# A change to a kernel

A Trainium2 kernel in raw Bass. Each change is traced through the code before it is run; then its result is given, and at the end why.

## The inputs

From the reference program:

~~~python
D_MODEL = 2048
BATCH = 1
SEQ = 256
DEPTH = 2
DEC_BATCH = 8
DEC_SEQ = 8
PAST_LEN = 2048
PAGE_SIZE = 128
M_HEADS = 8
M_DQK = D_MODEL // (2 * M_HEADS)
M_DV = D_MODEL // M_HEADS
M_CHUNK = 64
GATE_CAP = 15.0
H_DK = 128
H_HEADS = D_MODEL // H_DK
H_DV = D_MODEL // H_HEADS
H_FDIM = H_HEADS * H_DK
H_CHUNK = 32
FF_DIM = -(-8 * D_MODEL // (3 * 256)) * 256
N_MLSTM = (DEPTH + 1) // 2
N_HGRN = DEPTH // 2
M_IN = 2 * M_HEADS * M_DQK + 2 * M_HEADS * M_DV + 2 * M_HEADS
H_IN = 2 * H_FDIM + 2 * H_HEADS * H_DV
EPS = 1e-6
kernel_name = 'hybrid_mlstm_hgrn2_step'
_drawn_inputs = setup_inputs
def setup_inputs(seed: int = 0) -> dict:
    key = jax.random.key(seed)
    ks = jax.random.split(key, 24)
    nrm = jax.random.normal
    f32 = jnp.float32
    return {
        'x_prompt': nrm(ks[0], (BATCH, SEQ, D_MODEL), f32),
        'x_sample': nrm(ks[1], (DEC_BATCH, DEC_SEQ, D_MODEL), f32),
        'state_mlstm_C': 0.5 * nrm(ks[2], (N_MLSTM, DEC_BATCH, M_HEADS, M_DQK, M_DV), f32),
        'state_mlstm_n': jnp.abs(nrm(ks[3], (N_MLSTM, DEC_BATCH, M_HEADS, M_DQK), f32)),
        'state_mlstm_m': nrm(ks[4], (N_MLSTM, DEC_BATCH, M_HEADS), f32),
        'state_hgrn_S': 0.5 * nrm(ks[5], (N_HGRN, DEC_BATCH, H_HEADS, H_DK, H_DV), f32),
        'norm_mix_g': 1.0 + 0.02 * nrm(ks[6], (DEPTH, D_MODEL), f32),
        'norm_ffn_g': 1.0 + 0.02 * nrm(ks[7], (DEPTH, D_MODEL), f32),
        'norm_final_g': 1.0 + 0.02 * nrm(ks[8], (D_MODEL,), f32),
        'mlstm_w_in': nrm(ks[9], (N_MLSTM, D_MODEL, M_IN), f32) * D_MODEL ** -0.5,
        'mlstm_b_gates': jnp.concatenate([0.1 * nrm(ks[10], (N_MLSTM, M_HEADS), f32),
                                          3.0 + 3.0 * jax.random.uniform(ks[11], (N_MLSTM, M_HEADS), f32)], axis=-1),
        'mlstm_head_norm_g': 1.0 + 0.02 * nrm(ks[12], (N_MLSTM, M_HEADS * M_DV), f32),
        'mlstm_w_out': nrm(ks[13], (N_MLSTM, M_HEADS * M_DV, D_MODEL), f32) * (M_HEADS * M_DV) ** -0.5,
        'hgrn_w_in': nrm(ks[14], (N_HGRN, D_MODEL, H_IN), f32) * D_MODEL ** -0.5,
        'hgrn_lower_bounds': 0.1 * nrm(ks[15], (DEPTH, H_FDIM), f32),
        'hgrn_g_norm_g': 1.0 + 0.02 * nrm(ks[16], (N_HGRN, H_HEADS * H_DV), f32),
        'hgrn_w_out': nrm(ks[17], (N_HGRN, H_HEADS * H_DV, D_MODEL), f32) * (H_HEADS * H_DV) ** -0.5,
        'ffn_w_up': nrm(ks[18], (DEPTH, D_MODEL, 2 * FF_DIM), f32) * D_MODEL ** -0.5,
        'ffn_w_down': nrm(ks[19], (DEPTH, FF_DIM, D_MODEL), f32) * FF_DIM ** -0.5,
    }
def setup_inputs(seed=0):
    import zlib
    import numpy as np
    out = dict(_drawn_inputs(seed))
    spreads = {}
    factors = {'norm_final_g': 8.181,
     'mlstm_head_norm_g': 3.888,
     'hgrn_g_norm_g': 21.439,
     'norm_ffn_g': 2.93}
    for name, (base, spread) in spreads.items():
        noise = np.random.default_rng([zlib.crc32(name.encode()), seed]).standard_normal(out[name].shape)
        drawn = base * np.exp(spread * noise) if base else spread * noise
        out[name] = __import__('jax').numpy.asarray(drawn.astype(out[name].dtype))
    for name, factor in factors.items():
        out[name] = (out[name] * factor).astype(out[name].dtype)
    return out
~~~

## The kernel

This version passes the check below. Parts that the changes do not touch are left out, as marked.

~~~python
from contextlib import ExitStack
import concourse.bass as bass
from concourse import mybir
P = 128
D = 2048
KT = D // P
TP = 256
NB, TB = 8, 8
TS = NB * TB
T = TP + TS
ROW_GROUPS = 4
TW = T + TS
MH, MDV = 8, 256
# ... lines 14 to 21 left out
FAR = 1e30
# ... lines 23 to 28 left out
class Phase:
    def __init__(self, name, base, iters, per, k, ring, raw_before, weights, rows, columns, banks=2):
        self.name, self.base, self.iters, self.per, self.k = name, base, iters, per, k
        self.ring, self.raw_before, self.weights, self.rows, self.columns = ring, raw_before, weights, rows, columns
# ... lines 33 to 45 left out
class FirstTiles(Phase):
    ORDER = (0, 1, 2, 3, 4, 5, (0, 1), (2, 3), 6, 7)
    def __init__(self, name, base, raw_before, weights):
        super().__init__(name, base, 1, len(self.ORDER), KT, 3, raw_before, weights, weights.rearrange("(k p) m -> p k m", p=P), None)
    def small(self, s):
        return isinstance(self.ORDER[s], tuple)
# ... lines 52 to 63 left out
def plan(w_m_in, w_m_out, w_h_in, w_h_out, w_up, w_down):
    phases, raw = [], [0, 0, 0, 0]
    def add(name, iters, per, k, weights, row0, columns, ring=4, banks=2):
        rows = weights.rearrange("(k p) m -> p k m", p=P)[:, row0:row0 + k, :]
        base = phases[-1].end if phases else 0
        phases.append(Phase(name, base, iters, per, k, ring, list(raw), weights, rows, columns, banks))
        for slot in range(ring):
            raw[slot] += iters * per // ring
    def project(name, weights):
        base = phases[-1].end
        phases.append(FirstTiles(name + "_first", base, list(raw), weights))
        for s in range(phases[-1].per):
            raw[phases[-1].slot(s)] += 1
        add(name, 2, 4, KT, weights, 0, [((8 + s) * P, 4 * P) for s in range(4)])
        phases[-1].first_tile = 8
    def ffn(layer):
        for g, (first, n) in enumerate(GROUPS):
# ... lines 81 to 83 left out
    q, k, v, o = 0, MH * P, 2 * MH * P, 2 * MH * P + MH * MDV
    add("m_in", MH, 6, KT, w_m_in, 0,
        [(k, P), (v, MDV), (v + P, MDV), (q, P), (o, MDV), (o + P, MDV)], ring=3)
# ... lines 87 to 92 left out
def need(engine, semaphore, value):
    if not isinstance(value, int) or value > 0:
        engine.wait_ge(semaphore, value)
def trunk(nc, x_prompt, x_sample, C_in, n_in, m_in, S_in, norm_mix_g, norm_ffn_g, norm_final_g,
# ... lines 97 to 102 left out
    with ExitStack() as ctx:
        ctx.enter_context(nc.allow_non_contiguous_dma(reason="64 stabilisers and 16 biases, one word each"))
        def sb(name, shape, dt=F32):
            return ctx.enter_context(nc.sbuf_tensor(name, shape, dt))
        def sem(name):
            return ctx.enter_context(nc.semaphore(name))
# ... lines 109 to 112 left out
        g_lo = sb("g_lo", [P, KT, T], F32R)
# ... lines 114 to 117 left out
        ones = sb("ones", [P, P])
        tree_mask = sb("tree_mask", [P, len(LEVELS), 3 * 32], I8)
        own_group = sb("own_group", [P, ROW_GROUPS, 32], I8)
        seq_mask = sb("seq_mask", [P, NB])
        half_mask = sb("half_mask", [P, 2])
# ... lines 123 to 129 left out
        eps_col = sb("eps_col", [P, 1])
        n_cols = sb("n_cols", [P, NB, MH])
        n_new = sb("n_new", [P, (NB + 1) * MH])
        gate_cols = sb("gate_cols", [P, 3, 3, MH])
        spread = sb("spread", [P, NB + TS])
        gate_bias = sb("gate_bias", [40, 2])
        m0 = sb("m0", [MH, NB])
# ... lines 137 to 142 stand in the diff
                self.at = at
            def __call__(self, *shape, parts=P):
                n = 1
                for d in shape:
                    n *= d
                assert self.at + n <= ARENA, (self.at, n)
                v = arena[0:parts, self.at:self.at + n]
                self.at += n
# ... lines 151 to 153 left out
        def group(g):
            return slice(32 * g, 32 * g + 32)
# ... lines 156 to 161 left out
        def packed(v):
            return v.rearrange("p (g w) -> p g w", g=4)
# ... lines 164 to 168 left out
        NROWS = T + NB + TS + TW
        R_DECAY, R_INTER, R_EM = T, T + NB, T + NB + TS
        top = Carve(ARENA - (TP + P + TS))
        penal = top(TP + P + TS)
        n_stage = penal[0:(NB + 1) * MH, 0:P]
        rows_main = g_hi[:, KT - 2:, :].rearrange("p a t -> p (a t)")[:, 0:R_EM]
        head_rows = g_lo[:, KT - 2, 0:P]
        carve = Carve()
        x_tok = carve(3, D)
        vec_rows = carve(P, parts=7 * KT)
        bound_rows = carve(P, parts=2 * KT)
        n_rows = carve(P, parts=TS)
# ... lines 181 to 185 left out
        sq_diag = square.rearrange("p a t -> p (a t)")[:, 0:TP + TS]
        tree = carve(len(LEVELS), P)
        row_pick, wg = carve(40), carve(KT, 2 * MH)
        assert carve.at <= ARENA - (TP + P + TS)
        gate_parts = sumsq
        carve = Carve()
        carve.at = 2 * TW + 2 * TW + 2 * T
        z_gate, t_gate, row_b = carve(T), carve(T), carve(T)
        row_a, row_w = carve(TW), carve(TW)
        sum_restart, max_restart = carve(T), carve(T)
        rows8 = carve(NROWS, parts=MH)
        carve = Carve()
# ... lines 198 to 206 stand in the diff
        n_kept, n_head = carve(NB), carve(NB)
# ... lines 208 to 214 stand in the diff
        q_far = carve(SEG)
        at_q1 = carve.at - SEG - T + P
        q_across = arena[:, at_q1:at_q1 + 2 * (T - P)].rearrange("p (a s) -> p a s", a=2)[:, :, 0:SEG]
        hk, k0, hi_T = (carve(TW) for _ in range(3))
        k_exp = h_logf
        at_pairs = carve.at
        pairs = [carve(level_width(l)) for l in LEVELS]
# ... lines 222 to 228 left out
        S = carve(NB, P)
# ... lines 230 to 235 left out
        assert after_levels.at <= at_pairs + sum(level_width(l) for l in LEVELS)
        carve = Carve()
        fa, f_sig, f_full = carve(2, T), carve(2, T), carve(2, T)
        fu = carve(T)
        carve = Carve()
        y_tok = carve(3, D)
        y_T = carve(2, T)
        y_end = carve.at
        assert y_end <= ARENA - (TP + P + TS)
        bank = [ctx.enter_context(nc.psum_tensor(f"bank{i}", [P, 512], F32)) for i in range(8)]
        MX = bank[2:8]
# ... lines 247 to 251 left out
        squares_out = [v[:, 7:14, :].rearrange("p a t -> p (a t)")[:, half * D // 2:(half + 1) * D // 2]
                       for v in (g_hi, g_lo) for half in range(2)]
# ... lines 254 to 256 left out
        NEW_C, NEW_S = (0, 2, 3, 5), (0, 1, 2, 3)
        raw_landed = [sem(f"raw_landed{i}") for i in range(4)]
        passed = sem("passed")
        hi_done, lo_done = sem("hi_done"), sem("lo_done")
        gemm_done, evac_done = sem("gemm_done"), sem("evac_done")
        X_PARTS = ((0, 2), (2, 6), (6, 11), (11, KT))
        x_landed = [sem(f"x_landed{i}") for i in range(len(X_PARTS))]
        mix_landed, gains_landed, vectors_landed, wg_landed = (sem(n + "_landed") for n in ("mix", "gains", "vectors", "wg"))
        ones_ready, consts_ready, masks_ready = sem("ones_ready"), sem("consts_ready"), sem("masks_ready")
        x_turned, cols_turned, cols_kept = sem("x_turned"), sem("cols_turned"), sem("cols_kept")
        zeros_ready, wg_ready = sem("zeros_ready"), sem("wg_ready")
        x_kept_dve, x_kept_act = sem("x_kept_dve"), sem("x_kept_act")
        lb_diff, lb_exp = sem("lb_diff"), sem("lb_exp")
        gate_parts_done, gate_parts_kept, gates_done = sem("gate_parts_done"), sem("gate_parts_kept"), sem("gates_done")
        rows_hi, rows_ready = sem("rows_hi"), sem("rows_ready")
        gates_scaled, gates_capped, gates_summed, gates_exp = sem("gates_scaled"), sem("gates_capped"), sem("gates_summed"), sem("gates_exp")
        sq_cols_ready, sq_diag_ready = sem("sq_cols_ready"), sem("sq_diag_ready")
        rows_turned, rows_kept, m_stored = sem("rows_turned"), sem("rows_kept"), sem("m_stored")
        x_done, x_hi_done, x_sq_done, x_lo_done = sem("x_done"), sem("x_hi_done"), sem("x_sq_done"), sem("x_lo_done")
        sumsq_ready, sum_done, rstd_ready = sem("sumsq_ready"), sem("sum_done"), sem("rstd_ready")
        m_row, m_turned, m_kept, m_expo, m_weights = sem("m_row"), sem("m_turned"), sem("m_kept"), sem("m_expo"), sem("m_weights")
        m_den, m_ratio, m_oturned = sem("m_den"), sem("m_ratio"), sem("m_oturned")
# ... lines 279 to 285 stand in the diff
        g_gsig, g_scaled = sem("g_gsig"), sem("g_scaled")
        g_fsig, g_f, g_logf = sem("g_fsig"), sem("g_f"), sem("g_logf")
        g_sums, g_exps = sem("g_sums"), sem("g_exps")
        g_diff, g_pairexp = [sem(f"g_diff{i}") for i in range(3)], [sem(f"g_pairexp{i}") for i in range(3)]
        g_pair, g_keys, g_turned, g_levels = sem("g_pair"), sem("g_keys"), sem("g_turned"), sem("g_levels")
        g_ikept, g_kkept, g_ihalf, g_o, g_rstd, g_oturned = (sem("g_" + n) for n in ("ikept", "kkept", "ihalf", "o", "rstd", "oturned"))
        g_Sp = sem("g_Sp")
        g_S, g_full, g_hi_done, g_gated = sem("g_S"), sem("g_full"), sem("g_hi_done"), sem("g_gated")
        S_landed, S_stored = sem("S_landed"), sem("S_stored")
        f_a, f_sig_done, f_hidden = sem("f_a"), sem("f_sig_done"), sem("f_hidden")
        y_gained, y_turned, y_kept = sem("y_gained"), sem("y_turned"), sem("y_kept")
        y_scaled_dve, y_scaled_act, y_stored = sem("y_scaled_dve"), sem("y_scaled_act"), sem("y_stored")
# ... lines 298 to 304 left out
        def load_tile(sp, ph, it, s):
            n = ph.base + it * ph.per + s
            base, step = ph.columns[s]
            column = base + it * step if isinstance(it, int) else sp.snap(base + it * step)
            freed = n - 3 + 1
            need(sp, lo_done, 2 * freed if isinstance(it, int) else sp.snap(2 * freed))
            if not isinstance(it, int):
# ... lines 312 to 314 left out
        def half_of(ph, s, half):
            return slice(half * ph.blocks(s) * P // 2, (half + 1) * ph.blocks(s) * P // 2)
# ... lines 317 to 327 left out
        def split_low(dve, ph, it, s, parts=(0, 1)):
            n = ph.base + it * ph.per + s
            for half in parts:
                part = half_of(ph, s, half)
                dve.wait_ge(hi_done, 2 * n + half + 1)
                dve.tensor_tensor(split_into(w_lo, h_lo, ph, s)[:, part], raw[:, ph.slot(s), part],
                                  split_into(w_hi, h_hi, ph, s)[:, part].bitcast(F32), ALU.subtract).then_inc(lo_done, 1)
# ... lines 335 to 345 left out
        def small_tile(pe, ph, s, outs):
            pe.wait_ge(lo_done, 2 * (ph.base + s + 1))
            for t, out in enumerate(outs):
                for i in range(2):
                    c = slice((2 * i + t) * P, (2 * i + t + 1) * P)
# ... lines 351 to 353 left out
                    pe.matmul(out, tile_hi, g_lo[:, k, :], start=False, stop=False)
# ... lines 355 to 373 left out
        def x_tile_dve(dve, r, j, parity, first):
            if NORM_GAIN[r] is not None:
                dve.wait_ge(x_hi_done, r * KT + j + 1)
                dve.scalar_tensor_tensor(h_lo[:, bass.ds(j, 1), :], x[:, bass.ds(j, 1), :],
                                         gains[:, bass.ds(NORM_GAIN[r] + j, 1)],
                                         h_hi[:, bass.ds(j, 1), :].bitcast(F32),
                                         ALU.mult, ALU.subtract).then_inc(x_lo_done, 1)
# ... lines 381 to 391 left out
        def norm_pe(pe, r):
            pe.wait_ge(sumsq_ready, (r + 1) * KT)
            pe.matmul(MX[5][:, 0:T], ones[:, :], sumsq, start=True, stop=True).then_inc(sum_done, 1)
# ... lines 395 to 442 left out
        def _(pool):
# ... lines 444 to 447 left out
            pool.affine_select(out=ident[:, :], in_=ones[:, :], pattern=[[-1, P]], compare_op=ALU.is_equal,
                               fill=0.0, base=0, channel_multiplier=1).then_inc(ones_ready, 1)
# ... lines 450 to 462 left out
            pool.affine_select(out=penal[:, 0:TP], in_=penal[:, 0:TP], pattern=[[1, TP]], compare_op=ALU.is_ge,
                               fill=FAR, base=0, channel_multiplier=-1)
# ... lines 465 to 467 left out
            pool.affine_select(out=tail, in_=tail, pattern=[[TB, NB], [1, TB]], compare_op=ALU.is_ge,
                               fill=FAR, base=0, channel_multiplier=-1)
            pool.affine_select(out=seq_mask[:, :], in_=seq_mask[:, :], pattern=[[-TB, NB]], compare_op=ALU.is_ge,
                               fill=0.0, base=0, channel_multiplier=1)
            starts = [[-80, 2], [-32, 2], [-TB, 2]]
            pool.affine_select(out=quarters, in_=quarters, pattern=starts, compare_op=ALU.is_ge,
                               fill=0.0, base=0, channel_multiplier=1)
            pool.drain()
            pool.affine_select(out=quarters, in_=quarters, pattern=[[-step, n] for step, n in starts], compare_op=ALU.is_ge,
                               fill=0.0, base=TB - 1, channel_multiplier=-1)
            pool.affine_select(out=seq_mask[:, :], in_=seq_mask[:, :], pattern=[[TB, NB]], compare_op=ALU.is_ge,
                               fill=0.0, base=TB - 1, channel_multiplier=-1)
            pool.affine_select(out=tail, in_=tail, pattern=[[-TB, NB], [0, TB]], compare_op=ALU.is_ge,
                               fill=FAR, base=0, channel_multiplier=1)
# ... lines 482 to 488 left out
            levels = [(tree[:, i, :].rearrange("p (n h r) -> p n h r", h=2, r=l)[:, :, 1, :], P // (2 * l), l)
                      for i, l in enumerate(LEVELS[1:])]
# ... lines 491 to 495 left out
            for v, n, l in levels:
                pool.affine_select(out=v, in_=v, pattern=[[-2 * l, n], [0, l]], compare_op=ALU.is_ge,
                                   fill=0.0, base=0, channel_multiplier=1)
            pool.affine_select(out=diag, in_=diag, pattern=[[-1, P]], compare_op=ALU.is_equal,
                               fill=0.0, base=0, channel_multiplier=1)
            pool.affine_select(out=own_group[:, :, :], in_=own_group[:, :, :], pattern=[[-32, ROW_GROUPS], [0, 32]],
                               compare_op=ALU.is_ge, fill=0.0, base=0, channel_multiplier=1)
            pool.drain()
            for v, n, l in levels:
                pool.affine_select(out=v, in_=v, pattern=[[2 * l, n], [0, l]], compare_op=ALU.is_ge,
                                   fill=0.0, base=l - 1, channel_multiplier=-1)
            pool.affine_select(out=own_group[:, :, :], in_=own_group[:, :, :], pattern=[[32, ROW_GROUPS], [0, 32]],
                               compare_op=ALU.is_ge, fill=0.0, base=31, channel_multiplier=-1)
            pool.drain()
            for j in range(1, ROW_GROUPS):
# ... lines 511 to 516 left out
            pool.affine_select(out=sample, in_=sample, pattern=[[0, len(LEVELS)], [0, 32]], compare_op=ALU.is_ge,
                               fill=0.0, base=TS - 1, channel_multiplier=-1).then_inc(masks_ready, 1)
# ... lines 519 to 521 left out
            pool.dma_start(m_prompt[0].rearrange("a h -> h a"), row_m[0:MH, TP - 1:TP]).then_inc(m_stored, 16)
            pool.dma_start(m_out[0].rearrange("b h -> h b"), row_m[0:MH, TP + TB - 1:T:TB]).then_inc(m_stored, 16)
            pool.wait_ge(m_stored, 32)
            def store_C(h):
                pool.wait_ge(m_C1, h + 1)
                apart(pool)
                at = h
                pool.dma_start(C_dst[bass.ds(at, 1)], C).then_inc(C_stored, 16)
                pool.dma_start(C_prompt[0, 0, bass.ds(at, 1)], C_p).then_inc(C_stored, 16)
# ... lines 531 to 537 left out
            pool.dma_start(n_out[0].rearrange("b h c -> (b h) c"), n_stage[0:TS, :]).then_inc(n_stored, 16)
            pool.dma_start(n_prompt[0, 0], n_stage[TS:TS + MH, :]).then_inc(n_stored, 16)
# ... lines 540 to 542 left out
            def store_S(h):
                pool.wait_ge(g_S, h + 1)
                apart(pool)
                at = h
                pool.dma_start(S_dst[bass.ds(at, 1)], S).then_inc(S_stored, 16)
                pool.dma_start(S_prompt[0, 0, bass.ds(at, 1)], S_p).then_inc(S_stored, 16)
# ... lines 549 to 555 left out
        def _(act):
# ... lines 557 to 574 left out
            for at, out in enumerate(squares_out):
                b, half = divmod(at, 2)
                last = act.activation(out, x_tok[:, b, half * D // 2:(half + 1) * D // 2], ACT.Square,
                                      accum_out=sq_cols[:, at:at + 1])
# ... lines 579 to 581 left out
            def gate_rows():
# ... lines 583 to 590 left out
                act.activation(t_gate[32:32 + MH], t_gate[32:32 + MH], ACT.Ln, bias=ones[32:32 + MH, 0:1]).then_inc(gates_capped, 1)
# ... lines 592 to 595 left out
                act.activation(rows8[:, R_EM:R_EM + TP], row_m[0:MH, 0:TP], ACT.Exp, scale=-1.0)
                act.activation(in_quarters(rows8[:, R_EM + TP:]), packed(row_m[0:MH, TP:T]), ACT.Exp, scale=-1.0)
# ... lines 598 to 601 left out
            def m2(h):
                act.wait_ge(m_turned, h + 1)
                need(act, m_C1, h)
                act.activation(k_tok, MX[2][:, 0:3 * P].rearrange("p (a b) -> p a b", a=3), ACT.Copy)
                act.wait_ge(m_expo, h + 1)
                act.activation(spread[:, :], MX[0][:, T:T + NB + TS], ACT.Copy).then_inc(m_kept, 1)
                act.activation(att[:, 0:TP + P], att[:, 0:TP + P], ACT.Exp, scale=-1.0)
                act.activation(in_quarters(att[:, TP + P:]), in_quarters(att[:, TP + P:]), ACT.Exp, scale=-1.0).then_inc(m_weights, 1)
# ... lines 610 to 616 stand in the diff
                act.wait_ge(m_den, h + 1)
                for b in range(3):
                    last = act.activation(hs_tok[:, b, :], NUMERATORS[b][:, 0:MDV], ACT.Square, accum_out=sums[:, b:b + 1])
                last.then_inc(m_sq, 1)
                act.wait_ge(m_ratio, h + 1)
                act.activation(m_rs, sums, ACT.Ln, scale=1.0 / MDV, bias=eps_col[:, :])
                act.drain()
                act.activation(m_rs, m_rs, ACT.Exp, scale=-0.5).then_inc(m_rstd, 1)
# ... lines 625 to 647 left out
            def keep_y(j, parity):
# ... lines 649 to 651 left out
                at = j * P if isinstance(j, int) else act.snap(j * P)
                act.activation(y_tok[:, 0:2, bass.ds(at, P)], tile[:, 0:TP].rearrange("p (b c) -> p b c", b=2), ACT.Copy)
                act.activation(y_tok[0:TS, 2:3, bass.ds(at, P)],
                               tile[0:TS, TP:TP + P].rearrange("p (b c) -> p b c", b=1), ACT.Copy).then_inc(y_kept, 1)
# ... lines 656 to 673 left out
            def ffn(layer, r_in, r_out):
                pairs = 0
                for g, (first, n) in enumerate(GROUPS):
# ... lines 677 to 815 left out
        def _(dve):
# ... lines 817 to 831 left out
            for j in range(KT):
                dve.wait_ge(x_hi_done, j + 1)
                need(dve, x_kept_act, (j + 1) // 2)
                dve.scalar_tensor_tensor(h_lo[:, j, :], TURNED[j % 5][:, 0:T], gains[:, j:j + 1], h_hi[:, j, :].bitcast(F32),
                                         ALU.mult, ALU.subtract).then_inc(x_lo_done, 1)
# ... lines 837 to 848 left out
            dve.scalar_tensor_tensor(raw[0:TS, 3, :], x_tok[0:TS, 2, :], 1.0, x_tok[0:TS, 2, :], ALU.mult, ALU.mult,
                                     accum_out=sq_cols[0:TS, 4:5])
# ... lines 851 to 856 left out
            for b, n in enumerate((P, P, TS)):
# ... lines 858 to 860 left out
            def gate_rows():
# ... lines 862 to 864 left out
                for v, fill in ((sum_restart, 0.0), (max_restart, -FAR)):
                    dve.memset(v[0:MH, 0:1], fill)
                    dve.memset(v[0:MH, TP:T:TB], fill)
                dve.wait_ge(cols_turned, 2)
                dve.tensor_copy(bound_cols[:, 2:4, :], bank[3][:, 0:2 * KT].rearrange("p (l k) -> p l k", l=2))
                dve.tensor_copy(n_cols[:, :, :], bank[3][:, 2 * KT:2 * KT + TS].rearrange("p (b h) -> p b h", b=NB))
# ... lines 871 to 881 left out
                for l in range(2):
                    last = dve.tensor_tensor(bound_cols[:, l, :], bound_cols[:, 2 + l, :], bounds[:, 0, :], ALU.subtract)
# ... lines 884 to 897 left out
                dve.tensor_tensor(row_a[0:MH, 0:T], row_a[0:MH, 0:T], row_b[0:MH], ALU.subtract)
                dve.drain()
                dve.tensor_copy(row_m[0:MH], row_a[0:MH, 0:T])
                dve.tensor_copy(row_a[0:MH, T:TW], row_a[0:MH, TP:T])
                dve.drain()
                dve.tensor_scalar(row_m[0:MH, 0:1], row_a[0:MH, 0:1], 0.0, None, ALU.max)
                dve.tensor_tensor(row_m[0:MH, TP:T:TB], row_a[0:MH, TP:T:TB], m0[:, :], ALU.max)
                dve.drain()
                M = rows8[:, 0:T]
                dve.tensor_tensor_scan(M, max_restart[0:MH], row_m[0:MH], 0.0, ALU.add, ALU.max)
                dve.drain()
                M_seq = M[:, TP:T].rearrange("p (b t) -> p b t", b=NB)
                M_end = M_seq[:, :, TB - 1:TB]
                dve.tensor_tensor(row_m[0:MH], row_b[0:MH], M, ALU.add)
                dve.tensor_scalar(row_w[0:MH, 0:TP], row_a[0:MH, 0:TP], M[:, TP - 1:TP], None, ALU.subtract)
                dve.tensor_tensor(row_w[0:MH, TP:T].rearrange("p (b t) -> p b t", b=NB),
                                  row_a[0:MH, TP:T].rearrange("p (b t) -> p b t", b=NB),
                                  M_end.to_broadcast((MH, NB, TB)), ALU.subtract)
                dve.tensor_tensor(row_w[0:MH, T:TW].rearrange("p (b t) -> p b t", b=NB),
                                  row_a[0:MH, T:TW].rearrange("p (b t) -> p b t", b=NB),
                                  M_end.to_broadcast((MH, NB, TB)), ALU.subtract)
                dve.tensor_tensor(rows8[:, R_DECAY:R_INTER], m0[:, :], M[:, TP + TB - 1:T:TB], ALU.subtract)
                dve.tensor_tensor(rows8[:, R_INTER:R_EM].rearrange("p (b t) -> p b t", b=NB),
                                  m0[:, :].rearrange("p (b a) -> p b a", a=1).to_broadcast((MH, NB, TB)), M_seq,
                                  ALU.subtract).then_inc(gates_summed, 1)
            def lower_bounds():
# ... lines 924 to 933 left out
                dve.tensor_tensor(bounds[:, 0, :], bounds[:, 0, :], bound_cols[:, 2, :], ALU.subtract)
                dve.drain()
                dve.tensor_scalar(bounds[:, 1, :], bounds[:, 0, :], -1.0, 1.0, ALU.mult, ALU.add)
            def keep_gate_columns():
                dve.wait_ge(rows_turned, 1)
                turned = MX[1][:, 0:3 * 3 * MH].rearrange("p (w b h) -> p w b h", w=3, b=3)
                dve.tensor_copy(gate_cols[:, :, :, :], turned).then_inc(rows_kept, 1)
                dve.wait_ge(rows_hi, 1)
# ... lines 942 to 948 stand in the diff
            def evac_scaled(out, b, scale=None, cols=slice(0, T)):
                src = bank[b][:, cols]
                if scale is None:
                    return dve.tensor_tensor(out, src, rstd[:, cols], ALU.mult)
                return dve.scalar_tensor_tensor(out, src, scale, rstd[:, cols], ALU.mult, ALU.mult)
            def evac_twice(out, b, scale=None):
                evac_scaled(out[:, 0:T], b, scale)
                return evac_scaled(out[:, T:TW], b, scale, slice(TP, T))
# ... lines 957 to 965 left out
            def m1(h):
                need(dve, m_turned, h)
                dve.tensor_scalar(head_rows, ones[:, :], head_of_row[:, bass.ds(h, 1)], None, ALU.mult).then_inc(m_row, 1)
            def m2(h):
                dve.wait_ge(m_turned, h + 1)
                for out, src, blk in ((slice(0, TP), slice(0, TP), 0), (slice(TP, TP + P), slice(P, TP), 1)):
                    dve.scalar_tensor_tensor(att[:, out], MX[0][:, src], gate_cols[:, 0, blk, bass.ds(h, 1)],
                                             penal[:, out], ALU.subtract, ALU.max)
                dve.scalar_tensor_tensor(in_quarters(att[:, TP + P:]), packed(MX[0][:, TP:T]), gate_cols[:, 0, 2, bass.ds(h, 1)],
                                         packed(penal[:, TP + P:]), ALU.subtract, ALU.max).then_inc(m_expo, 1)
# ... lines 976 to 982 stand in the diff
                dve.tensor_copy(n_head.rearrange("p (b a) -> p b a", a=1), n_cols[:, :, bass.ds(h, 1)])
                dve.tensor_tensor(one_by_one(q_old), by_group(qT[:, TP:T]), by_group(spread[:, NB:]), ALU.mult).then_inc(m_qw, 1)
            def m5(h):
                dve.wait_ge(m_scores, h + 1)
# ... lines 987 to 996 stand in the diff
                    b = sequence(g, u)
                    last = dve.scalar_tensor_tensor(C[:, b, :], C[:, b, :], spread[:, b:b + 1],
                                                    MX[NEW_C[g]][:, u * MDV:(u + 1) * MDV], ALU.mult, ALU.add)
                return last
            def m6(h):
                dve.wait_ge(m_num, h + 1)
                for b in range(3):
                    last = dve.tensor_copy(den[:, b:b + 1], NUMERATORS[b][:, MDV:MDV + 1])
# ... lines 1005 to 1008 left out
                dve.tensor_tensor(den.rearrange("p (b a) -> p b a", a=1), den.rearrange("p (b a) -> p b a", a=1),
                                  gate_cols[:, 2, :, bass.ds(h, 1)], ALU.max)
# ... lines 1011 to 1020 left out
                for b in range(3):
                    last = dve.tensor_scalar(hs_tok[:, b, :], NUMERATORS[b][:, 0:MDV], den_inv[:, b:b + 1], None, ALU.mult)
                last.then_inc(m_hs, 1)
                dve.wait_ge(m_new0, h + 1)
                need(dve, C_stored, 32 * h)
                dve.tensor_copy(C_p, MX[4][:, 0:MDV])
                dve.tensor_copy(n_new[:, bass.ds(h + NB * MH, 1)], MX[4][:, MDV:MDV + 1])
                dve.tensor_tensor(n_kept.rearrange("p (b a) -> p b a", a=1), n_cols[:, :, bass.ds(h, 1)],
                                  spread[:, 0:NB].rearrange("p (b a) -> p b a", a=1), ALU.mult)
                dve.drain()
                dve.tensor_tensor(n_new[:, 0:NB * MH].rearrange("p (b h) -> p b h", b=NB)[:, :, bass.ds(h, 1)],
                                  n_kept.rearrange("p (b a) -> p b a", a=1),
                                  MX[4][:, MDV + 8:MDV + 8 + NB].rearrange("p (b a) -> p b a", a=1), ALU.add).then_inc(m_Cp, 1)
            def m7(h):
                dve.wait_ge(m_oturned, h + 1)
                dve.wait_ge(m_sig, h + 1)
                for i in range(2):
                    dve.scalar_tensor_tensor(g_hi[:, bass.ds(h * 2 + i, 1), :], M_TURNED[i][:, 0:T].rearrange("p (a t) -> p a t", a=1),
                                             gains[:, bass.ds(GAIN_M + i + h * 2, 1)], oT[:, i:i + 1, :], ALU.mult, ALU.mult)
                for i in range(2):
# ... lines 1041 to 1051 stand in the diff
                new_C(2)
                new_C(3).then_inc(m_C1, 1)
            def m_body(it, before):
                for s in range(6):
                    split_low(dve, M_IN, it, s)
                    if s == 0:
                        m_evac(before, 5)
                        m6(before)
# ... lines 1060 to 1084 left out
            def x_evac(ph, r, it, s):
# ... lines 1086 to 1091 left out
                if r is not None:
                    dve.wait_ge(evac_done, ph.base + n + 1)
                    dve.sem_inc(x_done, 1)
                    x_tile_dve(dve, r, j, s % 2, isinstance(j, int) and j == 0)
# ... lines 1096 to 1139 left out
            def ffn(layer, r_in, previous, behind_first=None):
                for g, (first, n) in enumerate(GROUPS):
                    up, down = by_name[f"up{layer}{g}"], by_name[f"down{layer}{g}"]
                    pairs = layer * (FF // P) + first
                    def evac(it, s):
# ... lines 1145 to 1159 left out
                        dve.tensor_tensor(g_lo[:, bass.ds(pair, 1), :], f_full[:, u:u + 1, :],
                                          g_hi[:, bass.ds(pair, 1), :].bitcast(F32), ALU.subtract).then_inc(f_hidden, 1)
# ... lines 1162 to 1177 left out
            def m_end0():
                dve.wait_ge(m_stored, 32)
# ... lines 1180 to 1195 left out
            def keep_normalisers():
                dve.wait_ge(n_turned, 1)
                dve.tensor_copy(n_stage, MX[0][0:(NB + 1) * MH, 0:P]).then_inc(n_done, 1)
# ... lines 1199 to 1312 left out
            def h10(h):
                dve.wait_ge(g_hi_done, h + 1)
                dve.tensor_tensor(g_lo[:, bass.ds(h, 1), :], h_y.rearrange("p (a t) -> p a t", a=1),
                                  g_hi[:, bass.ds(h, 1), :].bitcast(F32), ALU.subtract).then_inc(g_gated, 1)
# ... lines 1317 to 1388 left out
            for part in range(2):
                c = slice(part * D // 2, (part + 1) * D // 2)
                if part == 1:
                    dve.wait_ge(y_kept, KT)
                for b, n in ((0, P), (2, TS)):
# ... lines 1394 to 1396 left out
        def _(pe):
# ... lines 1398 to 1411 left out
            for j in range(KT):
                if j == X_PARTS[1][0]:
                    multiply_zeros(8, bank[1])
                for q, (j0, j1) in enumerate(X_PARTS):
# ... lines 1416 to 1423 left out
                for b, n in enumerate((P, P, TS)):
# ... lines 1425 to 1430 left out
            def gate_products(first, end):
# ... lines 1432 to 1435 left out
                for k in range(first, end):
                    last = pe.matmul(MX[0][32 * (k % 4):32 * (k % 4) + 2 * MH, 0:T], wg[:, k, :], x[:, k, :], start=(k < 4), stop=(k >= KT - 4),
                                     skip_group_check=True)
                return last
            def beside_second_tile(k):
# ... lines 1441 to 1445 left out
                if k == 11:
                    pe.wait_ge(sq_diag_ready, 1)
                    for b, n in enumerate((P, P, TS)):
                        last = pe.matmul(MX[5][:, b * P:b * P + n], ones[:, :], sq_diag[:, b * P:b * P + n], start=True, stop=True)
# ... lines 1450 to 1453 left out
                    pe.transpose(bank[3][:, 2 * KT:2 * KT + TS], n_rows, ident[0:TS, 0:TS])
# ... lines 1455 to 1480 left out
                turn(2, vT[:, 0, :])
                turn(3, vT[:, 1, :]).then_inc(m_vturned, 1)
            def m4(h):
                pe.wait_ge(m_expo, h + 1)
                pe.wait_ge(evac_done, M_IN.base + 6 * h + 4)
                pe.matmul(MX[0][:, 0:TP], kT[:, 0:P], qT[:, 0:TP], start=True, stop=True)
                pe.matmul(MX[0][:, TP:TP + P], kT[:, P:TP], qT[:, P:TP], start=True, stop=True)
                pe.matmul(MX[0][:, TP + P:TP + P + TS], kT[:, TP:TW], qT[:, TP:T], start=True, stop=True).then_inc(m_scores, 1)
# ... lines 1489 to 1496 stand in the diff
                pe.wait_ge(C_landed, 16 * (h + 1))
                for u in range(2):
                    for g in range(ROW_GROUPS):
                        pe.matmul(MX[5][group(g), 0:MDV], old_queries(q_old, g, u), C[:, 2 * g + u, :],
                                  start=(u == 0), stop=(u == 1), skip_group_check=True)
                for u in range(2):
                    for g in range(ROW_GROUPS):
                        pe.matmul(MX[5][group(g), MDV:MDV + 1], old_queries(q_old, g, u), n_head[:, 2 * g + u:2 * g + u + 1],
                                  start=False, stop=(u == 1), skip_group_check=True)
# ... lines 1506 to 1522 stand in the diff
                for i in range(2):
                    c = slice(i * P, (i + 1) * P)
                    for b in range(2):
                        pe.transpose(M_TURNED[i][:, b * P:(b + 1) * P], hs_tok[:, b, c], ident[:, :])
                    last = pe.transpose(M_TURNED[i][:, TP:TP + P].rearrange("p (u g r) -> p u g r", u=2, g=4), hs_tok[:, 2, c], picked_first)
                last.then_inc(m_oturned, 1)
                pe.wait_ge(m_vhalf, h + 1)
                need(pe, m_C1, h)
                new_C().then_inc(m_new1, 1)
# ... lines 1532 to 1551 left out
            def turn_y(j, parity):
                pe.wait_ge(y_gained, j + 1)
                need(pe, y_kept, j - 1)
                for b, n in enumerate((P, P, TS)):
                    last = pe.transpose(MX[parity][0:n, b * P:(b + 1) * P], y_T[:, parity, b * P:b * P + n], ident[:, :])
                last.then_inc(y_turned, 1)
            def x_phase(ph, before_k, first_tile=0):
# ... lines 1559 to 1561 left out
                for s in range(first_tile, 4):
                    products(pe, ph, 0, s, g_hi, g_lo, before_k if s == 0 else between(0, s))
                with pe.Fori(1, ph.iters) as it:
                    for s in range(4):
                        products(pe, ph, it, s, g_hi, g_lo, between(it, s))
            def ffn(layer, r_in):
                for g, (first, n) in enumerate(GROUPS):
# ... lines 1569 to 1580 left out
            def first_rest(ph, gated, states_new, heads, small_outs):
                pe.wait_ge(gated, heads)
                for s in (4, 5):
                    products(pe, ph, 0, s, g_hi, g_lo, None, s % 2)
# ... lines 1585 to 1587 left out
                for s in (8, 9):
                    products(pe, ph, 0, s, g_hi, g_lo, None, s % 2)
            products(pe, M_FIRST, 0, 0, g_hi, g_lo, None, 0)
            m6(MH - 1)
            for s in range(1, 4):
                products(pe, M_FIRST, 0, s, g_hi, g_lo, None, s % 2)
            first_rest(M_FIRST, m_gated, m_C1, MH, [MX[i][:, 0:T] for i in (1, 4, 0, 2)])
            x_phase(M_OUT, None)
            pe.transpose(MX[0][0:(NB + 1) * MH, 0:P], n_new[:, :], ident[:, :]).then_inc(n_turned, 1)
            ffn(0, 1)
            def near_products(li, left, right):
                for b in range(near_width(li) // 32):
                    for j in range(ROW_GROUPS if b < 2 else 2):
                        c = slice(b * P + 32 * j, b * P + 32 * j + 32)
                        last = pe.matmul(LEVEL[li][group(j), 32 * b:32 * b + 32], left[:, c], right[:, c], start=True, stop=True)
                return last
            def turn_values(h):
# ... lines 1605 to 1609 left out
                for b, src in enumerate((k_last, k0[:, P:TP], k0[:, TP:TW])):
                    pe.transpose(K_TURNED[:, b * P:(b + 1) * P], src, ident[:, :])
                pe.matmul(ACROSS, k0[:, 0:P], q_across, start=True, stop=True).then_inc(g_turned, 1)
            def by_columns(h):
                pe.wait_ge(g_pair, h + 1)
                for a in range(2):
                    for j in range(2):
                        pe.matmul(FAR_LEVEL[group(j), a * SEG:(a + 1) * SEG], k_far[:, a, 32 * j:32 * j + 32],
                                  q0[:, a * P + SEG:(a + 1) * P], start=True, stop=True)
                for b in range(2):
                    for j in (0, 2):
                        c = b * P + 32 * j
                        pe.matmul(LEVEL[0][group(j), 32 * b:32 * b + 32], pairs[0][:, c:c + 32], pairs[0][:, c + 32:c + 64],
# ... lines 1623 to 1627 left out
                for u in range(2):
                    for g in range(ROW_GROUPS):
                        last = pe.matmul(OLD[group(g)], old_queries(hq_old, g, u), S[:, 2 * g + u, :],
                                         start=(u == 0), stop=(u == 1), skip_group_check=True)
                last.then_inc(g_levels, 1)
            def h7(h):
# ... lines 1634 to 1636 left out
                pe.matmul(out[:, 0:P], scores[:, 0:P], i_tok[:, 0, :], start=False, stop=True, skip_group_check=True)
                pe.matmul(out[:, P:TP], scores[:, P:TP], i_tok[:, 1, :], start=False, stop=False, skip_group_check=True)
                pe.matmul(out[:, P:TP], scores_far, i_tok[:, 0, :], start=False, stop=True, skip_group_check=True)
                pe.matmul(out[:, TP:TP + P], scores[:, TP:], i_tok[:, 2, :], start=False, stop=True, skip_group_check=True)
# ... lines 1641 to 1668 left out
            pe.wait_ge(masks_ready, 1)
# ... lines 1670 to 1673 left out
            def last_heads(tile, k):
                at = (tile, k)
# ... lines 1676 to 1718 left out
~~~

## The check

Each version is built for the chip and then run in the instruction-level simulator with its race detector on. The run must end, and the outputs must be finite and agree with the reference within bounds. A version can fail by a data race, a semaphore race, a deadlock, NaN or inf, wrong values, a read of memory that it has not written, or a refusal by the build. The simulator fills memory that was never written with NaN and refuses most reads of bytes that still belong to an earlier tile. The race detector takes semaphore waits and drains, with what follows from them, as order. Queue order serves between TensorE's matmuls and transposes, except in the row-tile case below; on another engine it does not order a compute instruction's write after an earlier compute instruction's read, whatever the distance. It also counts as data races, when nothing orders them, two engines on one PSUM bank and 32-partition quadrant, reads included; two matmuls from different row tiles of one tiling mode into one bank and quadrant; and two Pool instructions in which different Q7 cores both read or both write the same 16 partitions, the cores being counted from each operand's start partition. A wait on an engine's compute instruction covers its earlier compute instructions. Most reads of SBUF or PSUM bytes last written under another tensor's name are refused, padding included.

## Change 1, to the kernel above

~~~diff
--- before.py
+++ after.py
@@ -137,6 +137,11 @@
         head_of_row = sb("head_of_row", [P, MH])
         GAIN_MIX, GAIN_FFN, GAIN_FINAL, GAIN_M, GAIN_H = (0, KT), (2 * KT, 3 * KT), 4 * KT, 5 * KT, 6 * KT
         ARENA = 9392
+        VW = MDV + 2
+        PARTS_AT, PARTS = 4976, 2 * (3 * VW + 3 * P + TP + 2 * P) + 2 * MDV + NB
+        with ExitStack() as same_place:
+            same_place.enter_context(nc.sbuf_tensor("below_parts", [P, PARTS_AT], F32))
+            parts = same_place.enter_context(nc.sbuf_tensor("parts", [P, PARTS], F32R))
         arena = sb("arena", [P, ARENA])
         class Carve:
             def __init__(self, at=0):
@@ -198,9 +203,6 @@
         kT, qT = carve(TW), carve(T)
         vT, oT = carve(2, TW), carve(2, T)
         k_tok = carve(3, P)
-        v_tok = carve(3, MDV + 1)
-        wk = carve(3, P)
-        v_half = carve(2 * MDV)
         att = carve(TP + 2 * P)
         C_p = carve(MDV)
         hs_tok = carve(3, MDV)
@@ -208,7 +210,18 @@
         den, den_inv, den_inv2, sums, m_rs = (carve(3) for _ in range(5))
         row_m = carve(T)
         q_old = carve(2 * (P + TB))
-        assert carve.at <= ARENA - (TP + P + TS), carve.at
+        assert carve.at <= PARTS_AT, carve.at
+        assert PARTS_AT + PARTS <= ARENA - (TP + P + TS), PARTS
+        v_hi, v_lo = (parts[:, i * 3 * VW:(i + 1) * 3 * VW].rearrange("p (a b) -> p a b", a=3) for i in range(2))
+        in_parts_at = 6 * VW
+        wk_hi, wk_lo = (parts[:, in_parts_at + i * 3 * P:in_parts_at + (i + 1) * 3 * P].rearrange("p (a b) -> p a b", a=3)
+                        for i in range(2))
+        in_parts_at += 6 * P
+        att_hi, att_lo = (parts[:, in_parts_at + i * (TP + 2 * P):in_parts_at + (i + 1) * (TP + 2 * P)] for i in range(2))
+        in_parts_at += 2 * (TP + 2 * P)
+        v_half_lo = parts[:, in_parts_at:in_parts_at + 2 * MDV]
+        seq_mask_r = parts[:, in_parts_at + 2 * MDV:]
+        v_half_hi = g_lo[:, KT - 2:, :].rearrange("p a t -> p (a t)")[:, P:P + 2 * MDV]
         C = raw[:, 3, :].rearrange("p (b v) -> p b v", b=NB)
         carve = Carve()
         hf, hg, hg_sig, hq, h_logf, hA, q_exp, q0 = (carve(T) for _ in range(8))
@@ -279,7 +292,7 @@
         m_wk, m_vturned, m_vkept, m_qw = sem("m_wk"), sem("m_vturned"), sem("m_vkept"), sem("m_qw")
         m_scores, m_att, m_num, m_hs = sem("m_scores"), sem("m_att"), sem("m_num"), sem("m_hs")
         m_sq, m_sig, m_rstd, m_gated = sem("m_sq"), sem("m_sig"), sem("m_rstd"), sem("m_gated")
-        m_new0, m_new1, m_vhalf = sem("m_new0"), sem("m_new1"), sem("m_vhalf")
+        m_new0, m_new1, m_vhalf, m_vlo = sem("m_new0"), sem("m_new1"), sem("m_vhalf"), sem("m_vlo")
         m_Cp, m_C0, m_C1 = sem("m_Cp"), sem("m_C0"), sem("m_C1")
         C_landed, C_stored = sem("C_landed"), sem("C_stored")
         n_turned, n_done, n_stored = sem("n_turned"), sem("n_done"), sem("n_stored")
@@ -610,7 +623,7 @@
             def m4(h):
                 act.wait_ge(m_vturned, h + 1)
                 for i in range(2):
-                    last = act.activation(v_tok[:, :, i * P:(i + 1) * P],
+                    last = act.activation(v_hi[:, :, i * P:(i + 1) * P],
                                           MX[2 + i][:, 0:3 * P].rearrange("p (a b) -> p a b", a=3), ACT.Copy)
                 last.then_inc(m_vkept, 1)
             def m6(h):
@@ -942,7 +955,10 @@
                 dve.tensor_tensor(rows_main[32:32 + MH], rows8[:, 0:R_EM], rows_main[0:MH].bitcast(F32),
                                   ALU.subtract).then_inc(rows_ready, 1)
                 dve.drain()
-                dve.memset(v_tok[:, :, MDV:MDV + 1], 1.0)
+                dve.tensor_copy(seq_mask_r, seq_mask[:, :])
+                for v, fill in ((v_hi, 1.0), (v_lo, 0.0)):
+                    for c, value in ((MDV, fill), (MDV + 1, 0.0)):
+                        dve.tensor_scalar(v[:, :, c:c + 1], ones[:, 0:3].rearrange("p (a b) -> p a b", b=1), value, None, ALU.mult)
                 dve.memset(att[:, TP + P:], 0.0)
                 dve.memset(q_old, 0.0)
                 dve.drain()
@@ -976,7 +992,11 @@
             def m3(h):
                 dve.wait_ge(m_kept, h + 1)
                 for blk in range(3):
-                    last = dve.tensor_scalar(wk[:, blk, :], k_tok[:, blk, :], gate_cols[:, 1, blk, bass.ds(h, 1)], None, ALU.mult)
+                    dve.tensor_scalar(wk_hi[:, blk, :], k_tok[:, blk, :], gate_cols[:, 1, blk, bass.ds(h, 1)], None, ALU.mult)
+                dve.drain()
+                for blk in range(3):
+                    last = dve.scalar_tensor_tensor(wk_lo[:, blk, :], k_tok[:, blk, :], gate_cols[:, 1, blk, bass.ds(h, 1)],
+                                                    wk_hi[:, blk, :].bitcast(F32), ALU.mult, ALU.subtract)
                 last.then_inc(m_wk, 1)
             def m4(h):
                 dve.drain()
@@ -987,10 +1007,21 @@
                 dve.wait_ge(m_weights, h + 1)
                 dve.tensor_tensor(att[:, 0:TP + P], att[:, 0:TP + P], MX[0][:, 0:TP + P], ALU.mult)
                 dve.tensor_tensor(in_quarters(att[:, TP + P:]), in_quarters(att[:, TP + P:]),
-                                  packed(MX[0][:, TP + P:TP + P + TS]), ALU.mult).then_inc(m_att, 1)
+                                  packed(MX[0][:, TP + P:TP + P + TS]), ALU.mult)
+                dve.drain()
+                dve.tensor_copy(att_hi, att)
+                dve.drain()
+                dve.tensor_tensor(att_lo, att, att_hi.bitcast(F32), ALU.subtract).then_inc(m_att, 1)
                 dve.wait_ge(m_vkept, h + 1)
-                for u in range(2):
-                    last = dve.tensor_scalar(v_half[:, u * MDV:(u + 1) * MDV], v_tok[:, 2, 0:MDV], half_mask[:, u:u + 1], None, ALU.mult)
+                for i in range(2):
+                    last = dve.tensor_tensor(v_lo[:, :, i * P:(i + 1) * P], MX[2 + i][:, 0:3 * P].rearrange("p (a b) -> p a b", a=3),
+                                             v_hi[:, :, i * P:(i + 1) * P].bitcast(F32), ALU.subtract)
+                last.then_inc(m_vlo, 1)
+                dve.drain()
+                for v_part, v in ((v_half_hi, v_hi), (v_half_lo, v_lo)):
+                    for u in range(2):
+                        last = dve.tensor_scalar(v_part[:, u * MDV:(u + 1) * MDV], v[:, 2, 0:MDV].bitcast(F32),
+                                                 half_mask[:, u:u + 1], None, ALU.mult)
                 last.then_inc(m_vhalf, 1)
             def new_C(g):
                 for u in range(2):
@@ -1041,11 +1072,11 @@
                     dve.scalar_tensor_tensor(oT[:, i, :], M_TURNED[i][:, 0:T], gains[:, bass.ds(GAIN_M + i + h * 2, 1)], oT[:, i, :],
                                              ALU.mult, ALU.mult)
                 dve.drain()
+                dve.wait_ge(m_new1, h + 1)
                 for i in range(2):
                     last = dve.tensor_tensor(g_lo[:, bass.ds(h * 2 + i, 1), :], oT[:, i:i + 1, :],
                                              g_hi[:, bass.ds(h * 2 + i, 1), :].bitcast(F32), ALU.subtract)
                 last.then_inc(m_gated, 1)
-                dve.wait_ge(m_new1, h + 1)
                 new_C(0)
                 new_C(1).then_inc(m_C0, 1)
             def m8(h):
@@ -1489,8 +1520,14 @@
             picked_first = ident[:, :].rearrange("p (g u r) -> p u g r", g=4, u=2)
             picked = ident[:, :].rearrange("p (g r) -> p g r", g=4)[:, :, 0:PICKED]
             def new_C():
-                for g in range(ROW_GROUPS):
-                    last = pe.matmul(MX[NEW_C[g]][:, 0:2 * MDV], wk[group(g), 2, :], v_half[group(g), :], start=True, stop=True)
+                for i, (keys, values) in enumerate(((wk_hi, v_half_hi), (wk_hi, v_half_lo), (wk_lo, v_half_hi))):
+                    for g in range(ROW_GROUPS):
+                        last = pe.matmul(MX[NEW_C[g]][:, 0:2 * MDV], keys[group(g), 2, :], values[group(g), :],
+                                         start=(i == 0), stop=(i == 2))
+                return last
+            def in_parts(out, left, right, columns, start, stop, skip=False):
+                for i, (a, b) in enumerate(((left[0], right[0]), (left[0], right[1]), (left[1], right[0]))):
+                    last = pe.matmul(out, a[:, columns], b, start=start and i == 0, stop=stop and i == 2, skip_group_check=skip)
                 return last
             def old_states(h):
                 pe.wait_ge(m_qw, h + 1)
@@ -1506,17 +1543,19 @@
             def m5(h):
                 old_states(h)
                 pe.wait_ge(m_att, h + 1)
-                pe.wait_ge(m_vkept, h + 1)
-                pe.matmul(MX[2][:, 0:MDV + 1], att[:, 0:P], v_tok[:, 0, :], start=True, stop=True)
-                pe.matmul(MX[3][:, 0:MDV + 1], att[:, P:TP], v_tok[:, 0, :], start=True, stop=False)
-                pe.matmul(MX[3][:, 0:MDV + 1], att[:, TP:TP + P], v_tok[:, 1, :], start=False, stop=True)
-                pe.matmul(MX[5][:, 0:MDV + 1], att[:, TP + P:], v_tok[:, 2, :], start=False, stop=True,
-                          skip_group_check=True).then_inc(m_num, 1)
+                pe.wait_ge(m_vlo, h + 1)
+                weights = (att_hi, att_lo)
+                values = [(v_hi[:, blk, :], v_lo[:, blk, :]) for blk in range(3)]
+                in_parts(MX[2][:, 0:VW], weights, values[0], slice(0, P), True, True)
+                in_parts(MX[3][:, 0:VW], weights, values[0], slice(P, TP), True, False)
+                in_parts(MX[3][:, 0:VW], weights, values[1], slice(TP, TP + P), False, True)
+                in_parts(MX[5][:, 0:VW], weights, values[2], slice(TP + P, TP + 2 * P), False, True, True).then_inc(m_num, 1)
                 need(pe, m_gated, h)
                 pe.wait_ge(m_wk, h + 1)
-                for b in range(2):
-                    pe.matmul(MX[4][:, 0:MDV + 1], wk[:, b, :], v_tok[:, b, :], start=(b == 0), stop=(b == 1))
-                pe.matmul(MX[4][:, MDV + 8:MDV + 8 + NB], wk[:, 2, :], seq_mask[:, :], start=True, stop=True).then_inc(m_new0, 1)
+                for blk in range(2):
+                    in_parts(MX[4][:, 0:VW], (wk_hi[:, blk, :], wk_lo[:, blk, :]), values[blk], slice(0, P), blk == 0, blk == 1)
+                pe.matmul(MX[4][:, MDV + 8:MDV + 8 + NB], wk_hi[:, 2, :], seq_mask_r, start=True, stop=False)
+                pe.matmul(MX[4][:, MDV + 8:MDV + 8 + NB], wk_lo[:, 2, :], seq_mask_r, start=False, stop=True).then_inc(m_new0, 1)
             def m6(h):
                 pe.wait_ge(m_hs, h + 1)
                 pe.wait_ge(m_Cp, h + 1)
~~~

### Trace

1. Hunks in order.
   - Arena: `below_parts` (4976 words) and F32R `parts` are allocated and released, then `arena` is allocated.
   - Carving: `v_tok`, `wk`, `v_half` leave the mLSTM carve, so everything carved after `k_tok` moves down.
   - Views: `v_hi/lo`, `wk_hi/lo`, `att_hi/lo`, `v_half_lo`, `seq_mask_r` in `parts`; `v_half_hi` in `g_lo`.
   - Semaphore: `m_vlo`.
   - ACT m4: writes `v_hi`.
   - DVE: `keep_gate_columns` fills columns 256 and 257; m3 makes the wk parts; m5 makes the att, v and v_half parts; m7 waits `m_new1` earlier.
   - PE: `new_C` and the `in_parts` calls of m5 use three products each, into MX[2..5] and NEW_C.

2. Space. VW = 258. PARTS = 2*(774+384+256+256)+512+8 = 3860 words. 4976+3860 = 8836, and ARENA-(256+128+64) = 8944, so the second assert holds. The offset 4976*4 = 19904 bytes is a multiple of 32. Views: 6*258 = 1548, +768 = 2316, +1024 = 3340, +512 = 3852, +8 = 3860, which fits exactly.

3. New mLSTM carve addresses, with T = 320 and TW = 384: kT 0, qT 384, vT 704, oT 1472, k_tok 2112, att 2496, C_p 3008, hs_tok 3264, n_kept/n_head 4032, the five den columns 4048, row_m 4063..4383, q_old 4383..4655. 4655 <= 4976 holds. Before, the 771+384+512 = 1667 removed words stood in front, so row_m was at 5730..6050.

4. Does any moved buffer share bytes with the gate rows, which live at the same time as row_m? That carve starts at 2*384+2*384+2*320 = 2176. z_gate 2176, t_gate 2496, row_b 2816, row_a 3136, row_w 3520, sum_restart 3904..4224, max_restart 4224..4544, rows8 4544..5320 (NROWS = 320+8+64+384 = 776). Old row_m at 5730 lay beyond 5320. New row_m at 4063..4383 lies over sum_restart columns 159..319 and max_restart columns 0..158. Both are on partitions 0:MH.

5. Is max_restart still needed once row_m is written? Order on DVE in `gate_rows`: `dve.memset(v[0:MH, 0:1], fill)` and `dve.memset(v[0:MH, TP:T:TB], fill)` prepare the restart rows. Later comes `dve.tensor_copy(row_m[0:MH], row_a[0:MH, 0:T])`, the two max fixes and a drain, then `dve.tensor_tensor_scan(M, max_restart[0:MH], row_m[0:MH], 0.0, ALU.add, ALU.max)`. The printed lines between the copy and the scan do not refill max_restart. So the scan reads data0[t] = row_m[161+t] for t = 0..158.
   - First trip, t = 0: state = max(0 + row_m[161], row_m[0]), where -FAR was meant.
   - Middle, t = 80: the previous state gains row_m[241], where 0 was meant.
   - Last bad trip, t = 158: it gains row_m[319].
   - From t = 159 the row is intact, and the -FAR at columns 256, 264, ... restarts the samples correctly.

   The prompt's M is therefore a running sum of unrelated values instead of a running maximum.

6. Does the damage cancel, since M is only a stabiliser? No. `row_m = row_b + M` goes directly out through `pool.dma_start(m_prompt[0]..., row_m[0:MH, TP - 1:TP])`. The a values include minus the cumulative log forget gate. With forget biases of 3 to 6, these grow over the prompt to roughly 1 to 20 by head. Ninety-five of them added give on the order of tens to over a thousand, against a true maximum of a few to about twenty. The prompt stabiliser output is finite and far off. The prompt C and n, scaled by exp(a - M_end), are wrong too.

7. Could this become NaN first? With m above about 100, both the weights and `Exp(-row_m)` underflow to 0, so `den` could reach 0. Lines 1011 to 1020, which turn den into den_inv and might add an epsilon, are left out. NaN is possible, not shown.

8. Is the overlap also an unordered access? All of it is on DVE: the copy follows the drain after the `row_a - row_b` subtraction, and the scan follows a drain, as does the later write of row_m. Reading row_b for that subtraction also means that the sum scan had finished with sum_restart, unless the left-out lines lack a drain. The names match too, both being `arena`, so no stale-name refusal arises. The overlap shows up in values only.

9. rows8 columns from 432 on lie under `parts`. The fills in `keep_gate_columns` come after `rows_turned`, `rows_hi` and a drain following the last printed rows8 read. Columns 256 and 257 of v, both parts, are written under `parts` before m5 reads them, and the other columns by ACT m4 and DVE m5. The memset of q_old covers rows8 columns 0..110 after the same drain. No failure is found here.

10. `v_half_hi` is g_lo flat 128..639 of blocks 14 and 15; head_rows is 0..127 of block 14, so they are disjoint. m7(7) writes g_lo blocks 14 and 15, and the moved `dve.wait_ge(m_new1, h + 1)` puts that after PE's reads. PE reaches m_new1 through `m_vhalf` and `need(pe, m_C1, h)`, both signalled by earlier DVE work, so there is no cycle.

11. v parts: DVE reads MX[2] and MX[3] after `m_vkept`, while PE writes those banks in m5 only after `m_vlo`. The next `v_half` write follows the previous head's m_new1 wait. A drain stands between the v_lo writes and the v_half reads. For wk and att, drains stand between high and low parts. Each VectorE subtraction has at most one PSUM input, as the Trainium skill's PSUM page requires.

12. PSUM accumulation. MX[4] columns 264..271 begin with start=True, which clears the bank's written bits. The 0:258 group is finished by then, and the second seq_mask product adds onto columns just set. MX[5] continues the old-state group with start=False; column 257 has a clear bit and is overwritten on first touch. `new_C` gives each row group its own bank, so row tiles never share one. Each closes.

13. Forecast: the certain fault on every schedule is row_m laid over max_restart, which corrupts the stabiliser scan and the prompt's stored stabiliser. Wrong finite values follow from printed lines; NaN through a zero denominator ranks second, since it hangs on left-out lines.

Verdict before the run: it gives wrong values (chance of passing: 4 in 100).

### Result

The version failed with a data race.

~~~text
RaceCondition: Single-core race (core 0)
WRITE(parts) without proper synchronization with prior op READ(arena) which is Pool instruction #56, but this WRITE is only synchronized with Pool instructions through #31.
Prior Instruction I-1133 :  PL TensorCopy out=[dt.int8@tree_mask_set+64:[[576, 128], [96, 6], [1, 32]]] in=[dt.float32@arena_set+7817:[[9392, 128], [128, 6], [1, 32]]] 
Current Instruction I-3285 : DVE TensorTensor out=[dt.float32r@parts_set+2828:[[3860, 128], [1, 512]]] in=[dt.float32@arena_set+2496:[[9392, 128], [1, 512]], dt.float32@parts_set+2316:[[3860, 128], [1, 512]]] op=AluOpType.subtract  update:S[m_att]++1
~~~

## Trying a fix

The message: DVE writes `att_lo` at `parts`+2828, arena words 7804 to 8315 (4976+2828=7804), while Pool instruction #56 reads `tree` from word 7817 into `tree_mask`. DVE is ordered only behind Pool's #31. The old mLSTM carve ended at 6322, below `tree`; `PARTS_AT, PARTS` set this off. `v_half_lo`, words 8316 to 8827, likely meets the same mask. Pool's `masks_ready` covers those reads, so DVE must await it before filling `parts`; `keep_gate_columns` does this once, ahead of both writes. Separately, step 5 stands: `row_m` at 4063 to 4382 corrupts `max_restart`. The restart rows need other words until the scan. Behind `rows8` they occupy 5320 to 5959, inside the former `x_tok` and clear of `row_m`; `rows8` stays at 4544.

~~~diff
--- before.py
+++ after.py
@@ -198,6 +198,7 @@
         z_gate, t_gate, row_b = carve(T), carve(T), carve(T)
         row_a, row_w = carve(TW), carve(TW)
+        carve.at += 2 * T
+        rows8 = carve(NROWS, parts=MH)
         sum_restart, max_restart = carve(T), carve(T)
-        rows8 = carve(NROWS, parts=MH)
         carve = Carve()
         kT, qT = carve(TW), carve(T)
@@ -956,4 +957,5 @@
                                   ALU.subtract).then_inc(rows_ready, 1)
                 dve.drain()
+                dve.wait_ge(masks_ready, 1)
                 dve.tensor_copy(seq_mask_r, seq_mask[:, :])
                 for v, fill in ((v_hi, 1.0), (v_lo, 0.0)):
~~~

The wait puts every Pool read of `tree` before DVE's writes of `att_lo` and `v_half_lo`, and the moved restart rows keep the stabiliser scan intact. Their new words end at 5960, below 8944, and ACT reaches `v_hi` over them only after `gates_summed`. Left-out Pool lines could make the new wait circular, though that is unlikely. Later phases that read `arena` words last written as `parts` are the larger remaining risk. Chance of passing: 72 in 100.

The patched version passed the check.

The run confirms the added order: no race is reported and the outputs agree. It does not prove the restart-row hunk, which no run tested alone. The patch cures the fault and was not run on a chip. The wait stands earlier than the race needs: DVE's fills in `keep_gate_columns` and all its later work now await the masks, where the reported write needs it only before `att_lo` in m5. That ACT follows `gates_summed` was guessed from left-out lines. The Pool copy named in the message is left out too, so its place ahead of `masks_ready` rests on the passing run.

## Why change 1 failed

The check's rule that a wait on an engine's compute instruction covers its earlier compute instructions, and so not later ones, decides it: DVE was ordered only behind Pool's #31, and the read is the later #56. Before the change no mLSTM buffer reached `tree`, which starts no lower than word 6528, the end of `n_rows`. The Trainium skill's big-picture page calls unsynchronised concurrent access a real hazard. On a chip a late Pool would copy attention residue into `tree_mask`. Whether Pool is ever that late is not run.

The trace in hindsight. Step 9 is where it went wrong. It compared `parts` only with rows8 and closed with "No failure is found here". Against the other carves, step 2 tested only the upper limit, and step 8 tested only the row_m overlap for order. The setup carve was never laid against `parts`.

Printed code bounds it. `tree` (768 words) starts at or above 6528. It is followed by 40+256 words under the limit 8944, so it ends by 8648, wholly inside 4976 to 8835. Before the patch, the only printed wait on `masks_ready` was `pe.wait_ge(masks_ready, 1)`, late on PE.

Steps 4 and 5 recount correctly: row_m at 4063 does lie over max_restart, so wrong values are likely, but not run. Step 13 still misranked it, since the race stops the run before outputs are compared. Step 6's magnitudes were estimates.

To carry over. When a change lays a new tensor over arena words, compare its whole range with every carve of that arena, setup scratch included. Wherever they overlap, check that the old values are no longer needed, and that the new accesses are ordered after the old reads and writes, by waits and drains or by what follows from them. The same holds for buffers that a change only moves within the arena.
